# A change to a kernel

A Trainium2 kernel in raw Bass. Each change is traced through the code before it is run; then its result is given, and at the end why.

## The inputs

From the reference program:

~~~python
D_MODEL = 1024
BATCH = 1
SEQ = 512
DEPTH = 1
MIX_WIDTH = D_MODEL
CONV_CH = MIX_WIDTH // 2
RWKV_CH = MIX_WIDTH - CONV_CH
RWKV_HEAD = 64
RWKV_HEADS = RWKV_CH // RWKV_HEAD
CONV_WIDTH = 31
LORA_W = 64
LORA_A = 64
LORA_G = 128
RWKV_PROJ = 3 * RWKV_CH + LORA_W + LORA_A + LORA_G
IN_PROJ = 2 * CONV_CH + RWKV_PROJ
RWKV_SPLITS = [RWKV_CH, 2 * RWKV_CH, 3 * RWKV_CH, 3 * RWKV_CH + LORA_W, 3 * RWKV_CH + LORA_W + LORA_A]
PEER_HEADS = 8
PEER_NKEYS = 128
PEER_EXPERTS = PEER_NKEYS * PEER_NKEYS
PEER_DQ = 256
PEER_TOPK = 16
PEER_CHUNK = 128
RMS_EPS = 1e-6
LN_EPS = 1e-5
GN_EPS = 64e-5
F32 = jnp.float32
DEPTH_2 = 2
N_A = DEPTH_2 // 2
N_B = DEPTH_2 - N_A
DIFF_HEADS = 8
DIFF_HEAD_DIM = 64
DIFF_V_DIM = 2 * DIFF_HEAD_DIM
DIFF_QK_WIDTH = DIFF_HEADS * 2 * DIFF_HEAD_DIM
DIFF_V_WIDTH = DIFF_HEADS * DIFF_V_DIM
MLA_HEADS = 8
MLA_NOPE = 128
MLA_ROPE = 64
MLA_V = 128
Q_LORA = 384
KV_LORA = 256
D_FF = 4 * D_MODEL
ROPE_THETA = 10000.0
EPS = 1e-6
SUBLN_EPS = 1e-5
def setup_inputs(seed=0):
    out = dict(first_inputs(seed))
    for name, value in second_inputs(seed + 1).items():
        if name != "x":
            out[name + "_2"] = value
    return out
def setup_inputs(seed=0):
    import zlib
    import numpy as np
    out = dict(_drawn_inputs(seed))
    spreads = {}
    factors = {'norm_mix_g': 4.313,
     'conv_ln_w': 4.015,
     'conv_ln_b': 3.507,
     'rwkv_a0': 3.829,
     'rwkv_k_k': 2.708,
     'rwkv_k_a': 2.687,
     'rwkv_gn_w': 7.374,
     'rwkv_gn_b': 3.138,
     'norm_ffn_g': 8.0,
     'attn_norm_g_2': 3.04,
     'lambda_q2_2': 8.0,
     'lambda_k2_2': 6.97,
     'subln_g_2': 4.493,
     'kv_in_norm_g_2': 8.0,
     'kv_norm_g_2': 8.0,
     'q_norm_g_2': 8.0,
     'mlp_norm_g_2': 2.766,
     'final_norm_g_2': 8.018,
     'lambda_q1_2': 6.306,
     'lambda_k1_2': 3.106}
    for name, (base, spread) in spreads.items():
        noise = np.random.default_rng([zlib.crc32(name.encode()), seed]).standard_normal(out[name].shape)
        drawn = base * np.exp(spread * noise) if base else spread * noise
        out[name] = __import__('jax').numpy.asarray(drawn.astype(out[name].dtype))
    for name, factor in factors.items():
        out[name] = (out[name] * factor).astype(out[name].dtype)
    return out
~~~

## The kernel

This version passes the check below. Parts that the changes do not touch are left out, as marked.

~~~python
from contextlib import ExitStack
import itertools
import math
import numpy as np
import concourse.bass as bass
from concourse import mybir
F32 = mybir.dt.float32
F32R = mybir.dt.float32r
U32 = mybir.dt.uint32
ALU = mybir.AluOpType
ACT = mybir.ActivationFunctionType
AX = mybir.AxisListType.X
# ... lines 13 to 49 left out
    same = (r // 64) == (c // 64)
# ... lines 51 to 67 left out
TILES = {"ada_w": (2048, 24, 8), "w_in": (2048, 11, 8), "w_out": (2048, 4, 8), "peer_w_q": (2048, 8, 8),
# ... lines 69 to 89 left out
    def tick(self, name, key=None, by=1):
        self.n[name] = self.n.get(name, 0) + by
        if key is not None:
            self.mark(name, key)
        return self.sem(name), by
    def mark(self, name, key):
        at = (name, key)
        assert not self.sure or self.value[at] == self.n[name], at
        self.value[at] = self.n[name]
    def at(self, name, key):
        return self.sem(name), self.value[(name, key)] if self.sure else 1
    def last(self, name, back=0):
        return self.sem(name), max(self.n.get(name, 0) - back, 0)
# ... lines 103 to 130 left out
def split_slots(plan):
    last, before = {4: None, 5: None, 6: None, 7: None}, {}
    keys = [k for k in plan if len(k) == 3]
    for key in keys:
# ... lines 135 to 139 left out
        slot = min(slots, key=lambda s: -1 if last[s] is None else plan[last[s]][0])
        before[key], last[slot] = last[slot], key
        plan[key] = plan[key][0:2] + (slot,)
    return before
class Net:
    def __init__(self, nc, ctx, dram):
        self.nc, self.d = nc, dram
        self.count = c = Counts(nc, ctx)
        self.tick, self.mark, self.at, self.last = c.tick, c.mark, c.at, c.last
# ... lines 149 to 151 left out
        self.spot, self.turn = {}, 0
        self.used, self.emptied = {}, {}
        self.place_of, self.nbank, self.banks, self.freed = {}, 0, NBANK, [()] * NBANK
        base, total = 16512, COLS
        def plain(name, a0, a1):
            return nc.alloc_sbuf_tensor_at(name, [128, a1 - a0], F32, offset=base + 4 * a0)
        self.ps = ctx.enter_context(nc.psum_tensor("ps", [128, NBANK, 512], F32))
# ... lines 159 to 161 left out
        at = 4096 + NC1
        self.vec = m[:, at:at + NVEC]
        self.modv = m[:, at + NVEC:at + NVEC + 48]
        self.small = m[:, at + NVEC + 48:at + NVEC + 304]
# ... lines 166 to 184 left out
        self.A = [(self.uh[:, k, :], self.ul[:, k, :]) for k in range(8)]
# ... lines 186 to 188 left out
    def C(self, name):
        a = CCOL[name]
        return self.const[:, a:a + 128] if a < NC1 else self.masks[:, a - NC1:a - NC1 + 128]
# ... lines 192 to 202 left out
        before, self.freed[b], self.place_of[tile] = self.freed[b], freed, b
# ... lines 204 to 214 left out
    def sp_load(self, e, key):
        name, i = key[0:2]
        width, slot = TILES[name][0], self.plan[key][1]
        before = self.before(key, 1)
# ... lines 219 to 223 left out
    def act_hi(self, e, key):
        n, slot, h = self.plan[key]
        width = TILES[key[0]][0]
        e.wait_ge(*self.at(f"raw{slot}", key))
        before = self.before(key, 2)
# ... lines 229 to 231 left out
    def pool_lo(self, e, key):
        n, slot, h = self.plan[key]
# ... lines 234 to 243 left out
    def pe_gemm(self, e, name, chunks, x, ready, S, freed, first=None):
# ... lines 245 to 264 left out
        b, before = self.bank(tile, freed)
# ... lines 266 to 273 left out
            e.tensor_scalar(self.rtmp[:, 128 * i:128 * i + 128], self.C("ident"), stat[:, i:i + 1], None,
                            ALU.mult).then_inc(*self.tick(S, (tile, i)))
    def pe_spread(self, e, tile, S, diagonals, freed):
        b, before = self.bank(tile, freed)
# ... lines 278 to 285 left out
        b, before = self.bank(tile, freed)
# ... lines 287 to 301 left out
                          stat[:, 8 * i:8 * i + 8].unsqueeze(2).broadcast_to([128, 8, 64])).then_inc(*self.tick(S, (tile, "row", i)))
    def pe_head_rows(self, e, R, tile, S, dve, freed):
        at = []
        for q in range(4):
            b, before = self.bank((tile, "bank", q), freed(q))
# ... lines 307 to 310 left out
            e.wait_ge(*self.at(dve, (tile, "row", i)))
# ... lines 312 to 324 left out
        b, before = self.bank(tile, freed)
# ... lines 326 to 340 left out
        b, before = self.bank(tile, freed)
        for f in before:
            e.wait_ge(*self.at(*f))
        at = 0
# ... lines 345 to 352 left out
        for row, ready in rows:
# ... lines 354 to 362 left out
        at = 0
# ... lines 364 to 394 left out
        S, D_ = "mix_act", "mix_dve"
# ... lines 396 to 405 left out
        e.activation(r, r, ACT.Sqrt, bias=0.0, scale=1.0).then_inc(*self.tick(S, "root"))
# ... lines 407 to 431 left out
        S = "mix_pool"
# ... lines 433 to 448 left out
        S, A_, P_ = "mix_dve", "mix_act", "mix_pe"
# ... lines 450 to 457 left out
            e.tensor_tensor(self.gel[0], self.gel[0], self.gel[1 + i % 2], ALU.add).then_inc(*self.tick(S, ("sq", i)))
# ... lines 459 to 462 left out
        e.tensor_copy(r, self.bk("sums")[:, 0:4]).then_inc(*self.tick(S, "sums"))
# ... lines 464 to 532 left out
        S, D_ = "mix_pe", "mix_dve"
# ... lines 534 to 551 left out
    def pe_prep(self, e):
        S, A_, D_ = "prep_pe", "prep_act", "prep_dve"
        lo, sq = fmat(self.half(6)[:, 0:1024]), fmat(self.half(18))
        R = [self.half(17)[:, 0:512], self.half(17)[:, 512:1024]]
        def row(*chunks):
            parts = []
            for c in chunks:
                slot = self.plan[("ada_w", c)][1]
# ... lines 560 to 599 left out
    def act_prep(self, e):
        S, D_, P_ = "prep_act", "prep_dve", "prep_pe"
        h = self.half
        k_, lo, g, conv = fmat(h(10)), fmat(h(6)[:, 0:1024]), fmat(h(5)), fmat(h(8))
        sg, cum, a, pd, pi, sq = (fmat(h(i)) for i in (11, 12, 13, 15, 16, 18))
# ... lines 605 to 626 left out
        e.activation(stat, stat, ACT.Sqrt, bias=0.0, scale=1.0).then_inc(*self.tick(S, "root"))
        e.wait_ge(*self.at(D_, "cum"))
        e.activation(pi, cum, ACT.Exp, bias=0.0, scale=CDECAY).then_inc(*self.tick(S, "pi"))
        e.activation(sg, sg, ACT.Exp, bias=0.0, scale=-CDECAY).then_inc(*self.tick(S, "pp"))
        e.activation(pd, cum, ACT.Exp, bias=0.0, scale=-CDECAY).then_inc(*self.tick(S, "pd"))
        self.mark(S, "end")
    def pool_prep(self, e):
        S = "prep_pool"
# ... lines 635 to 638 left out
    def dve_prep(self, e):
        S, A_, P_ = "prep_dve", "prep_act", "prep_pe"
# ... lines 641 to 644 left out
        R = [h(17)[:, 0:512], h(17)[:, 512:1024]]
# ... lines 646 to 653 left out
        row = self.rtmp[0:1, :]
# ... lines 655 to 707 left out
        self.st = [self.half(18)[:, 0:512], self.half(18)[:, 512:1024]]
# ... lines 709 to 729 left out
    def blocks(self, src, dst, g):
# ... lines 731 to 736 left out
        b, before = self.bank(tile, freed)
# ... lines 738 to 745 left out
        D_, A_, G_ = "chunk_dve", "chunk_act", "chunk_pool"
# ... lines 747 to 790 left out
        S, P_ = "chunk_act", "chunk_pe"
# ... lines 792 to 821 left out
        S, P_, D_ = "chunk_pool", "chunk_pe", "chunk_dve"
# ... lines 823 to 845 left out
        S, P_ = "chunk_dve", "chunk_pe"
# ... lines 847 to 871 left out
            e.tensor_tensor(m4(X[:, c]), m4(X[:, c]), bc(self.C("ident")), ALU.add).then_inc(*self.tick(S))
            e.tensor_tensor(m4(XT[:, c]), m4(MT[:, c]), bc(self.C("t1")), ALU.mult).then_inc(*self.tick(S))
            e.wait_ge(*self.last(S))
            e.tensor_tensor(m4(XT[:, c]), m4(XT[:, c]), bc(self.C("ident")),
                            ALU.add).then_inc(*self.tick(S, (g, "X", 1, cc)))
# ... lines 877 to 900 left out
    def pe_run(self, e, g):
        D_, A_ = "chunk_dve", "chunk_act"
        Ab, Rb, TB, TK, TV, XT, NT, RBT, RKT = self.sets[g % 2]
        m4, ident = self.m4, self.C("ident")
# ... lines 905 to 927 left out
        S, P_ = "chunk_act", "chunk_pe"
# ... lines 929 to 942 left out
        S, P_ = "chunk_dve", "chunk_pe"
# ... lines 944 to 976 left out
        S = "chunk_pe"
# ... lines 978 to 985 left out
        S = "chunk_pool"
# ... lines 987 to 994 left out
        S = "chunk_dve"
# ... lines 996 to 1002 left out
        S, D_ = "chunk_pe", "chunk_dve"
        conv, x2 = fmat(self.half(8)), self.shared[5]
        b, before = self.bank("cmean", (D_, "cmean"))
# ... lines 1006 to 1019 left out
    def act_conv_norm(self, e):
        S, D_ = "chunk_act", "chunk_dve"
        conv, x2 = fmat(self.half(8)), self.shared[5]
        sq, mu = x2[:, 0:512], x2[:, 512:1024]
# ... lines 1024 to 1032 left out
        e.activation(stat, stat, ACT.Sqrt, bias=0.0, scale=1.0).then_inc(*self.tick(S, "croot"))
# ... lines 1034 to 1039 left out
    def dve_conv_norm(self, e):
        S, P_, A_ = "chunk_dve", "chunk_pe", "chunk_act"
        conv, x2 = fmat(self.half(8)), self.shared[5]
        sq, mu, stat = x2[:, 0:512], x2[:, 512:1024], self.small[:, 236:240]
# ... lines 1044 to 1078 left out
    def pe_out(self, e):
        S, D_, A_ = "out_pe", "out_dve", "out_act"
        sq, R = fmat(self.half(10)), [self.half(2)[:, 0:512], self.half(2)[:, 512:1024]]
# ... lines 1082 to 1094 left out
    def act_out(self, e):
        S, D_, P_ = "out_act", "out_dve", "out_pe"
        sq, yc, conv = fmat(self.half(10)), fmat(self.half(1)), fmat(self.half(8))
# ... lines 1098 to 1107 left out
        e.activation(stat, stat, ACT.Sqrt, bias=0.0, scale=1.0).then_inc(*self.tick(S, "root"))
# ... lines 1109 to 1121 left out
        S, A_, P_ = "out_dve", "out_act", "out_pe"
# ... lines 1123 to 1162 left out
    def act_before_norm(self, e, j, S, D_, x_done, dst=None, gain=None, second=None, ready=()):
# ... lines 1164 to 1181 left out
    def dve_before_norm(self, e, j, S, A_, dst=None, gain=None, two=False):
# ... lines 1183 to 1228 left out
        self.sums = [un[:, 6144 + 1024 * i:7168 + 1024 * i] for i in range(2)]
# ... lines 1230 to 1281 left out
        S, D_, A_ = "peer_pe", "peer_dve", "peer_act"
# ... lines 1283 to 1311 left out
        S, D_, P_ = "peer_act", "peer_dve", "peer_pe"
# ... lines 1313 to 1317 left out
        e.activation(r, r, ACT.Sqrt, bias=0.0, scale=1.0).then_inc(*self.tick(S, "root"))
# ... lines 1319 to 1339 left out
        S = "peer_pool"
# ... lines 1341 to 1349 left out
        S, A_, P_ = "peer_dve", "peer_act", "peer_pe"
# ... lines 1351 to 1384 left out
        S, D_, A_ = "peer_pe", "peer_dve", "peer_act"
# ... lines 1386 to 1412 left out
        S, P_, D_ = "peer_act", "peer_pe", "peer_dve"
# ... lines 1414 to 1449 left out
        S, P_, A_ = "peer_dve", "peer_pe", "peer_act"
# ... lines 1451 to 1469 left out
        S, P_, A_ = "peer_dve", "peer_pe", "peer_act"
# ... lines 1471 to 1513 left out
        S = "peer_pool"
        lows = [k for k in self.keys if len(k) == 3]
        at = 0
# ... lines 1517 to 1543 left out
        S, D_, A_ = "peer_pe", "peer_dve", "peer_act"
# ... lines 1545 to 1562 left out
        S = "peer_pe"
# ... lines 1564 to 1574 left out
        S, D_, P_ = "peer_act", "peer_dve", "peer_pe"
# ... lines 1576 to 1599 left out
        S, c, k = "peer_act", slice(n % 128, n % 128 + 1), n % 128
# ... lines 1601 to 1618 left out
        S, A_, P_ = "peer_dve", "peer_act", "peer_pe"
# ... lines 1620 to 1636 left out
    def dve_dot(self, e, n):
        S, r = "peer_dve", self.row_of(n)
# ... lines 1639 to 1647 left out
        e.scalar_tensor_tensor(out=self.junk[n % 2 if n < 256 else 1], in0=self.rows[r][:, 0:1024], scalar=1.0, in1=xn,
                               op0=ALU.mult, op1=ALU.mult,
                               accum_out=self.dots[:, n % 128:n % 128 + 1]).then_inc(*self.tick(S, ("dot", n)))
# ... lines 1651 to 1656 left out
    def tail_tiles(self):
        def plain(name, at, n):
            return self.nc.alloc_sbuf_tensor_at(name, [128, n], F32, offset=16512 + 4 * at)[:, :]
# ... lines 1660 to 1674 left out
        B, A = (cols(split(f"ts{i}", a, 4096), 256) for i, a in enumerate((t, u)))
        for h in range(2):
            H = Half(h, slice(256 * h, 256 * h + 256))
            H.B, H.A = ([(x[:, k, :], x[:, 8 + k, :]) for k in range(8)] for x in (B, A))
            H.gel = [plain(f"gel{h}{i}", gel + 256 * i, 256) for i in range(4)]
            H.diag, H.rs = plain(f"diag{h}", A_TMP, 256), plain(f"rs{h}", A_TMP + 256, 256)
            H.q, H.k = cols(plain(f"q{h}", w, 2048), 256), cols(plain(f"k{h}", w + 2048, 2048), 256)
            H.v = cols(plain(f"v{h}", w + 4096, 2048), 1024)
            H.o = cols(plain(f"o{h}", t, 2048), 256)
            H.rc, H.rsin = plain(f"rc{h}", t + 2048, 256), plain(f"rsin{h}", t + 2304, 256)
            H.tmps = [plain(f"tmp{h}{i}", t + 2560 + 256 * i, 256) for i in range(4)]
            H.sq = [plain(f"sq{h}{i}", t + 3584 + 256 * i, 256) for i in range(2)]
            wide = 256 + 256 * h
            H.wide = wide
# ... lines 1689 to 1694 stand in the diff
            H.kpe = plain(f"kpe{h}", w + 5888, 256)
            H.qn, H.qr = cols(plain(f"qn{h}", t, 2048), 256), cols(plain(f"qr{h}", t + 2048, 1024), 256)
            H.ccq = [plain(f"ccq{h}{i}", t + 3072 + 256 * i, 256) for i in range(3)]
# ... lines 1698 to 1703 stand in the diff
        self.kA, self.vA = cols(plain("ka", ring, 2048), 256), cols(plain("va", ring + 2048, 2048), 1024)
        self.knA, self.vmA = cols(plain("kna", ring + 4096, 2048), 256), cols(plain("vma", ring + 6144, 2048), 1024)
        self.krA = cols(plain("kra", un + 4096, 512), 256)
    def slot(self, tile, freed):
        b, before = self.bank(tile, freed)
        return self.ps[:, b, :], before
    def bh(self, tile, n=256):
        return self.ps[:, self.place_of.get(tile, 0), 0:n]
# ... lines 1712 to 1716 left out
    def tail_gemm(self, e, H, name, x, ready, S, freed, each=None):
        width, n, nk = TILES[name]
        cw = width // nk
        for c in range(n):
            key = (name, c, H.h)
            wh, wl = self.parts(key, cw)
            e.wait_ge(*self.at("lo", key))
            for j in range(c * (cw // 128), (c + 1) * (cw // 128)):
                s = slice(128 * j - c * cw, 128 * j - c * cw + 128)
                o, before = self.slot((S, name, j), freed(j))
                for f in before:
                    e.wait_ge(*self.at(*f))
                for k in range(nk):
                    if ready is not None and j == 0:
                        e.wait_ge(*self.at(*ready(k)))
                    for i, (l, r) in enumerate(self.terms(wh[:, k, s], wl[:, k, s], *x(k))):
                        ins = e.matmul(o[:, 0:256], l, r, start=k == 0 and i == 0, stop=k == nk - 1 and i == 2)
                ins.then_inc(*self.tick(S, (name, j)))
                self.used[key] = (S, (name, j))
                if each is not None:
                    each(j)
                yield nk / 8
            self.spot[key] = self.turn
    def tail_sums(self, e, acc, tile, S, freed):
        o, before = self.slot(tile, freed)
# ... lines 1742 to 1748 left out
        o, before = self.slot(tile, freed)
# ... lines 1750 to 1752 left out
    def act_root(self, e, tile, P_, at, S, root, dim, eps, dst=None, n=256):
        x = self.bh(tile, n)
        e.wait_ge(*self.at(P_, at))
        e.activation(x if dst is None else dst, x, ACT.Sqrt, bias=self.eps(eps), scale=1.0 / dim).then_inc(*self.tick(S, root))
# ... lines 1757 to 1860 left out
    def attention(self, H, scores, softmaxed, turn, meet):
        blocks = [(hh, qb) for hh in range(8) for qb in (2 * H.h, 2 * H.h + 1)]
        for n in range(len(blocks) + 3):
            if n < 16:
                scores(n, *blocks[n])
            if 1 <= n <= 16:
                softmaxed(n - 1, *blocks[n - 1])
            if 2 <= n <= 17:
                turn(n - 2, *blocks[n - 2])
            if n >= 3:
# ... lines 1871 to 1878 stand in the diff
        o, before = self.slot((S, "turn", n), (A_, ("turn", n)))
        for f in before:
            e.wait_ge(*self.at(*f))
        e.wait_ge(*self.at(D_, ("soft", n)))
        for kb in range(qb + 1):
            ins = e.transpose(o[:, 128 * kb:128 * kb + 128], a[:, 128 * kb:128 * kb + 128], self.C("ident"))
        ins.then_inc(*self.tick(S, ("turn", n)))
    def act_turn(self, e, S, n, qb, aT, P_):
        e.wait_ge(*self.at(P_, ("turn", n)))
        e.copy(aT[:, 0:128 * (qb + 1)], self.bh((P_, "turn", n), 128 * (qb + 1))).then_inc(*self.tick(S, ("turn", n)))
    def pe_meet(self, e, H, S, n, hh, qb, vA, v, aT, A_, freed):
# ... lines 1890 to 1892 left out
        e.wait_ge(*self.at(A_, ("turn", n)))
# ... lines 1894 to 1897 left out
        ins.then_inc(*self.tick(S, ("meet", n)))
# ... lines 1899 to 1939 left out
    def pe_diff(self, e, H):
# ... lines 1941 to 1962 left out
        def scores(n, hh, qb):
            w, qs = 128 * (qb + 1), self.queries(H, qb)
            own = 256 * h
            for c in range(2):
                p = slice(64 * c, 64 * c + 64)
                o, freed = self.slot((S, "score", n, c), (A_, ("exp", n, c)))
                for f in freed:
                    e.wait_ge(*self.at(*f))
                if n == 0 and c == 0:
                    e.wait_ge(*self.at(D_, ("roped", 15)))
                    if h:
                        e.wait_ge(*self.at("ld_ka", 0))
                if h:
                    e.matmul(o[:, 0:256], H.q[p, hh, qs], self.kA[p, hh, :], start=True, stop=True)
                e.matmul(o[:, own:w], H.q[p, hh, qs], H.k[p, hh, 0:w - own], start=True, stop=False)
                e.matmul(o[:, 128 * qb:w], self.C("ident"), self.C("causal"), start=False,
                         stop=True).then_inc(*self.tick(S, ("score", n, c)))
        def turn(n, hh, qb):
            self.pe_turn(e, S, n, qb, H.E[n % 4], A_, D_)
        def meet(n, hh, qb):
            if n == 0:
                e.wait_ge(*self.at(D_, ("w_v", 3, 0)))
                e.wait_ge(*self.at(A_, ("w_v", 3, 1)))
# ... lines 1986 to 1992 stand in the diff
            e.wait_ge(*self.at(*f))
        for hh in range(8):
            e.wait_ge(*self.at(A_, ("sq", hh)))
            ins = e.matmul(o[0:8, 0:256], self.one_of_8(hh), H.q[:, hh, :], start=hh == 0, stop=hh == 7)
        ins.then_inc(*self.tick(S, "sub"))
        for pair in range(4):
            o, freed = self.slot((S, "sub", pair), (D_, ("o", 2 * pair + 1)))
# ... lines 2000 to 2008 left out
    def act_diff(self, e, H):
        h, small = H.h, self.small
        S, D_, P_ = f"diff{h}_act", f"diff{h}_dve", f"diff{h}_pe"
        if h == 0:
            lp = small[:, 100:102]
            e.wait_ge(*self.at(P_, "lambda"))
            e.activation(lp, self.bh("lambda", 2), ACT.Exp, bias=0.0, scale=1.0).then_inc(*self.tick(S, "lambda"))
# ... lines 2016 to 2027 left out
        for c in range(4):
# ... lines 2029 to 2032 left out
            e.activation(H.v[:, 1, 256 * c:256 * c + 256], self.bh((P_, "w_v", c, 1)), ACT.Identity, bias=0.0,
                         scale=small[:, 245:246]).then_inc(*self.tick(S, ("w_v", c, 1)))
            self.act_ahead(e, "w_v", 2 * c + 1, h)
            yield 1
        if h == 0:
            e.wait_ge(*self.at(D_, ("w_v", 3, 0)))
            e.wait_ge(*self.at(S, ("w_v", 3, 1)))
            e.dma_start(self.d["kept_kv"][0], H.k.rearrange("p k n -> p (k n)")).then_inc(*self.tick("st_ka", 0, 16))
            e.dma_start(self.d["kept_kv"][1], H.v.rearrange("p k n -> p (k n)")).then_inc(*self.tick("st_va", 0, 16))
        def scores(n, hh, qb):
            w, ee = 128 * (qb + 1), H.E[n % 4]
            for c in range(2):
                st = small[:, 104 + 8 * (n % 4) + 4 * c:108 + 8 * (n % 4) + 4 * c]
                if n == 0 and c == 0:
                    e.wait_ge(*self.at(P_, ("w_v", 3, 1)))
                if n >= 4 and c == 0:
                    e.wait_ge(*self.at(P_, ("turn", n - 4)))
                e.wait_ge(*self.at(D_, ("max", n, c)))
                e.activation(ee[:, H.wide * c:H.wide * c + w], self.bh((P_, "score", n, c), w), ACT.Exp, bias=st[:, 1:2],
                             scale=0.125, accum_out=st[:, 2:3]).then_inc(*self.tick(S, ("exp", n, c)))
        def turn(n, hh, qb):
            if n >= 4:
                e.wait_ge(*self.at(P_, ("meet", n - 4)))
            self.act_turn(e, S, n, qb, H.aT[n % 4], P_)
        def meet(n, hh, qb):
            e.wait_ge(*self.at(P_, ("meet", n)))
            e.copy(H.o[:, hh, self.queries(H, qb)], self.bh((P_, "meet", n), 128)).then_inc(*self.tick(S, ("o", n)))
# ... lines 2060 to 2066 stand in the diff
        e.activation(r, r, ACT.Sqrt, bias=self.eps(1)[0:8, :], scale=1.0 / 128).then_inc(*self.tick(S, "sub"))
        for hh in range(8):
            e.wait_ge(*self.at(D_, ("o", hh)))
            e.copy(H.A[hh][0], H.o[:, hh, :]).then_inc(*self.tick(S, ("uh", hh)))
        yield from self.act_residual(e, H, S, D_, P_, "w_o_a", self.gain("mlp_norm_g_2"))
    def act_residual(self, e, H, S, D_, P_, name, gain):
        for j in range(8):
# ... lines 2074 to 2080 left out
    def dve_residual(self, e, H, S, A_, P_, name, gain):
        self.mark(S, "before")
        for j in range(8):
            x = self.xT[:, j, H.hs]
            e.wait_ge(*self.at(P_, (name, j)))
            e.tensor_tensor(x, x, self.bh((P_, name, j)), ALU.add).then_inc(*self.tick(S, ("x", j)))
# ... lines 2087 to 2090 left out
    def dve_diff(self, e, H):
        h, small = H.h, self.small
        S, A_, P_ = f"diff{h}_dve", f"diff{h}_act", f"diff{h}_pe"
        lp, nl, sg8 = small[:, 100:102], small[:, 102:103], small[:, 103:104]
# ... lines 2095 to 2123 left out
        for c in range(4):
            yield 1
            e.wait_ge(*self.at(P_, ("w_v", c, 0)))
            e.tensor_scalar(H.v[:, 0, 256 * c:256 * c + 256], self.bh((P_, "w_v", c, 0)), small[:, 244:245], None,
                            ALU.mult).then_inc(*self.tick(S, ("w_v", c, 0)))
            yield 1
        def scores(n, hh, qb):
            w = 128 * (qb + 1)
            for c in range(2):
                st = small[:, 104 + 8 * (n % 4) + 4 * c:108 + 8 * (n % 4) + 4 * c]
                e.wait_ge(*self.at(P_, ("score", n, c)))
                e.tensor_reduce(st[:, 0:1], self.bh((P_, "score", n, c), w), AX, ALU.max).then_inc(*self.tick(S))
                e.wait_ge(*self.last(S))
                e.tensor_scalar(st[:, 1:2], st[:, 0:1], -0.125, None, ALU.mult).then_inc(*self.tick(S, ("max", n, c)))
        def softmaxed(n, hh, qb):
            w, ee, wide = 128 * (qb + 1), H.E[n % 4], H.wide
            s0 = small[:, 104 + 8 * (n % 4):108 + 8 * (n % 4)]
            s1 = small[:, 108 + 8 * (n % 4):112 + 8 * (n % 4)]
            e.wait_ge(*self.at(A_, ("exp", n, 1)))
            e.reciprocal(s0[:, 3:4], s0[:, 2:3]).then_inc(*self.tick(S))
            e.reciprocal(s1[:, 3:4], s1[:, 2:3]).then_inc(*self.tick(S))
            e.wait_ge(*self.last(S))
            e.tensor_scalar(s1[:, 3:4], s1[:, 3:4], nl, None, ALU.mult).then_inc(*self.tick(S))
            e.wait_ge(*self.last(S))
            e.tensor_scalar(ee[:, wide:wide + w], ee[:, wide:wide + w], s1[:, 3:4], None, ALU.mult).then_inc(*self.tick(S))
# ... lines 2149 to 2155 stand in the diff
        def normed(hh):
            o, r = H.o[:, hh, :], self.bh((P_, "sub", hh // 2), 512)
            e.wait_ge(*self.at(P_, ("sub", hh // 2)))
            e.scalar_tensor_tensor(out=o, in0=o, scalar=sg8, in1=r[:, 256 * (hh % 2):256 * (hh % 2) + 256], op0=ALU.mult,
                                   op1=ALU.mult).then_inc(*self.tick(S, ("o", hh)))
        def low(hh):
            e.wait_ge(*self.at(A_, ("uh", hh)))
            e.tensor_tensor(H.A[hh][1], H.o[:, hh, :], H.A[hh][0].bitcast(F32),
                            ALU.subtract).then_inc(*self.tick(S, ("ul", hh)))
# ... lines 2165 to 2177 left out
    def mlp_of(self, H, i):
        st, before = f"mlp{i}{H.h}", ("diff", "mla")[i] + f"{H.h}_dve"
        return st, before, f"w_up_{i}", f"w_down_{i}", (H.B, self.gain("kv_in_norm_g_2")) if i == 0 else (None, None)
    def pe_mlp(self, e, H, i):
        st, before, up, down, _ = self.mlp_of(H, i)
# ... lines 2183 to 2294 left out
    def pe_mla(self, e, H):
# ... lines 2296 to 2323 left out
        def scores(n, hh, qb):
            w, qs, own = 128 * (qb + 1), self.queries(H, qb), 256 * h
            o, freed = self.slot((S, "score", n), (A_, ("exp", n)))
            for f in freed:
                e.wait_ge(*self.at(*f))
            e.wait_ge(*self.at(A_ if hh % 2 else D_, ("qn", hh)))
            if n == 0:
                e.wait_ge(*self.at(D_, ("roped", 3)))
                e.wait_ge(*self.at(A_, ("ukv_v", 1, 1)))
                if h:
                    e.wait_ge(*self.at("ld_kna", 0))
                    e.wait_ge(*self.at("ld_kra", 0))
            if h:
                e.matmul(o[:, 0:256], H.qn[:, hh, qs], self.knA[:, hh, :], start=True, stop=False)
                e.matmul(o[:, 0:256], H.qr[:, hh // 2, qs], self.krA[:, hh % 2, :], start=False, stop=True)
            e.matmul(o[:, own:w], H.qn[:, hh, qs], H.kn[:, hh, 0:w - own], start=True, stop=False)
            e.matmul(o[:, own:w], H.qr[:, hh // 2, qs], H.kr[:, hh % 2, 0:w - own], start=False, stop=False)
            e.matmul(o[:, 128 * qb:w], self.C("ident"), self.C("causal"), start=False,
                     stop=True).then_inc(*self.tick(S, ("score", n)))
        def turn(n, hh, qb):
            self.pe_turn(e, S, n, qb, H.mE[n % 4], A_, D_)
        def meet(n, hh, qb):
# ... lines 2346 to 2353 stand in the diff
        S, D_, P_ = f"mla{h}_act", f"mla{h}_dve", f"mla{h}_pe"
        g2 = self.gain("attn_norm_g_2", 8)
        def following(j):
            e.activation(H.A[j][0], self.xT[:, j, H.hs], ACT.Identity, bias=0.0,
                         scale=g2(j)).then_inc(*self.tick(S, ("next", j)))
        def squares(tile, cc):
            for i in range(len(cc)):
                e.activation(H.gel[1 + i % 2] if i else H.gel[0], cc[i], ACT.Square, bias=0.0,
                             scale=1.0).then_inc(*self.tick(S, (tile, "sq", i)))
        def highs(tile, n, first):
            for i in range(n):
                e.wait_ge(*self.at(D_, (tile, "y", i)))
                e.copy(H.A[first + i][0], H.gel[i]).then_inc(*self.tick(S, (tile, "uh", i)))
# ... lines 2367 to 2415 left out
        for j in range(8):
            e.wait_ge(*self.at(P_, ("uq_n", j)))
            if j % 2:
                e.copy(H.qn[:, j, :], self.bh((P_, "uq_n", j))).then_inc(*self.tick(S, ("qn", j)))
                self.act_ahead(e, "uq_n", j // 2, h)
            yield 0.375
        e.wait_ge(*self.at(D_, ("roped", 3)))
        if h == 0:
            e.wait_ge(*self.at(S, ("qn", 7)))
            e.dma_start(self.d["kept_kv"][2], H.kn.rearrange("p k n -> p (k n)")).then_inc(*self.tick("st_kna", 0, 16))
            e.dma_start(self.d["kept_kv"][3], H.vm.rearrange("p k n -> p (k n)")).then_inc(*self.tick("st_vma", 0, 16))
            e.dma_start(self.d["kept_kr"], H.kr.rearrange("p k n -> p (k n)")).then_inc(*self.tick("st_kra", 0, 16))
        yield 1
        def scores(n, hh, qb):
            w, st = 128 * (qb + 1), small[:, 104 + 4 * (n % 4):108 + 4 * (n % 4)]
            if n >= 4:
                e.wait_ge(*self.at(P_, ("turn", n - 4)))
            e.wait_ge(*self.at(D_, ("max", n)))
            e.activation(H.mE[n % 4][:, 0:w], self.bh((P_, "score", n), w), ACT.Exp, bias=st[:, 1:2],
                         scale=192.0 ** -0.5, accum_out=st[:, 2:3]).then_inc(*self.tick(S, ("exp", n)))
        def turn(n, hh, qb):
            if n >= 4:
                e.wait_ge(*self.at(P_, ("meet", n - 4)))
            self.act_turn(e, S, n, qb, H.maT[n % 4], P_)
        def meet(n, hh, qb):
# ... lines 2441 to 2447 stand in the diff
        S, A_, P_ = f"mla{h}_dve", f"mla{h}_act", f"mla{h}_pe"
        g2 = self.gain("attn_norm_g_2", 8)
        def following(j):
            hi, lo = H.A[j]
            e.wait_ge(*self.at(A_, ("next", j)))
            e.scalar_tensor_tensor(out=lo, in0=self.xT[:, j, H.hs], scalar=g2(j), in1=hi.bitcast(F32), op0=ALU.mult,
                                   op1=ALU.subtract).then_inc(*self.tick(S, ("next", j)))
        def add(tile, n):
            for i in range(1, n):
                e.wait_ge(*self.at(A_, (tile, "sq", i)))
                e.wait_ge(*self.last(S))
                e.tensor_tensor(H.gel[0], H.gel[0], H.gel[1 + i % 2], ALU.add).then_inc(*self.tick(S, (tile, "sq") if i == n - 1 else None))
        def scaled(tile, cc, gain):
            r = self.bh((P_, tile, "sums"))
            e.wait_ge(*self.at(A_, (tile, "root")))
            e.reciprocal(r, r).then_inc(*self.tick(S))
# ... lines 2464 to 2467 left out
        def lows(tile, n, first):
            for i in range(n):
                hi, lo = H.A[first + i]
                e.wait_ge(*self.at(A_, (tile, "uh", i)))
                e.tensor_tensor(lo, H.gel[i], hi.bitcast(F32), ALU.subtract).then_inc(*self.tick(S, (tile, "ul", i)))
# ... lines 2473 to 2511 left out
        for c in range(2):
# ... lines 2513 to 2517 left out
            if c == 0:
# ... lines 2519 to 2521 left out
                e.tensor_copy(H.kr[64:128, 1, :], H.kpe[64:128, :]).then_inc(*self.tick(S))
# ... lines 2523 to 2525 left out
        for j in range(8):
            if j % 2 == 0:
                e.wait_ge(*self.at(P_, ("uq_n", j)))
                e.tensor_copy(H.qn[:, j, :], self.bh((P_, "uq_n", j))).then_inc(*self.tick(S, ("qn", j)))
# ... lines 2530 to 2533 left out
        def scores(n, hh, qb):
            w, st = 128 * (qb + 1), small[:, 104 + 4 * (n % 4):108 + 4 * (n % 4)]
            e.wait_ge(*self.at(P_, ("score", n)))
            e.tensor_reduce(st[:, 0:1], self.bh((P_, "score", n), w), AX, ALU.max).then_inc(*self.tick(S))
            e.wait_ge(*self.last(S))
            e.tensor_scalar(st[:, 1:2], st[:, 0:1], -(192.0 ** -0.5), None, ALU.mult).then_inc(*self.tick(S, ("max", n)))
        def softmaxed(n, hh, qb):
            w, st, ee = 128 * (qb + 1), small[:, 104 + 4 * (n % 4):108 + 4 * (n % 4)], H.mE[n % 4]
            e.wait_ge(*self.at(A_, ("exp", n)))
            e.reciprocal(st[:, 3:4], st[:, 2:3]).then_inc(*self.tick(S))
            e.wait_ge(*self.last(S))
            e.tensor_scalar(ee[:, 0:w], ee[:, 0:w], st[:, 3:4], None, ALU.mult).then_inc(*self.tick(S, ("soft", n)))
        def meet(n, hh, qb):
            hi, lo = H.A[hh]
            qs = self.queries(H, qb)
# ... lines 2549 to 2555 stand in the diff
        self.pe_norm_sums(e, H, S, (D_, ("y", 7)), f"mlp1{H.h}_dve")
        yield 2
        yield 2
    def act_final(self, e, H):
        P_ = f"final{H.h}_pe"
        self.act_root(e, (P_, "sums"), P_, "sums", f"final{H.h}_act", "root", D, 0)
        yield 4
    def dve_final(self, e, H):
# ... lines 2564 to 2567 left out
        e.reciprocal(r, r).then_inc(*self.tick(S))
# ... lines 2569 to 2675 left out
def build(nc, dram, out):
    with ExitStack() as ctx:
# ... lines 2678 to 2687 left out
        block = ctx.enter_context(nc.Block())
# ... lines 2689 to 2755 left out
~~~

## The check

Each version is built for the chip and then run in the instruction-level simulator with its race detector on. The run must end, and the outputs must be finite and agree with the reference within bounds. A version can fail by a data race, a semaphore race, a deadlock, NaN or inf, wrong values, a read of memory that it has not written, or a refusal by the build. The simulator fills memory that was never written with NaN and refuses most reads of bytes that still belong to an earlier tile.

## Change 1, to the kernel above

~~~diff
--- before.py
+++ after.py
@@ -1689,6 +1689,7 @@
             H.E = [plain(f"e{h}{i}", u + 2 * wide * i, 2 * wide) for i in range(4)]
             aT = un + 4608 if h else t + 2560
             H.aT = [plain(f"at{h}{i}", aT + wide * i, wide) for i in range(4)]
+            H.aT2 = [plain(f"ap{h}{i}", aT + 512 * i, 384) for i in range(2)]
             H.kn, H.vm = cols(plain(f"kn{h}", w, 2048), 256), cols(plain(f"vm{h}", w + 2048, 2048), 1024)
             H.kr, H.cc = cols(plain(f"kr{h}", w + 4096, 512), 256), cols(plain(f"cc{h}", w + 4608, 768), 256)
             H.mrc, H.mrsin = plain(f"mrc{h}", w + 5376, 256), plain(f"mrsin{h}", w + 5632, 256)
@@ -1698,6 +1699,7 @@
             H.mtmps = [plain(f"mtmp{h}{i}", t + 3072 + 256 * i, 256) for i in range(2)]
             aT = un + 4608 if h else t + 3072
             H.maT = [plain(f"mat{h}{i}", aT + wide * i, wide) for i in range(4)]
+            H.maT2 = [plain(f"map{h}{i}", aT + 512 * i, 384) for i in range(2)]
             H.mE = [plain(f"me{h}{i}", gel + wide * i, wide) for i in range(4)]
             halves.append(H)
         self.halves = halves
@@ -1871,8 +1873,42 @@
                 meet(n - 3, *blocks[n - 3])
             yield 1.2
     @staticmethod
-    def nothing(n, hh, qb):
+    def nothing(*block):
         return None
+    def pairs(self, scores, softmaxed, turn, meet):
+        for n in range(11):
+            if n < 8:
+                scores(n)
+            if 1 <= n <= 8:
+                softmaxed(n - 1)
+            if 2 <= n <= 9:
+                turn(n - 2)
+            if n >= 3:
+                meet(n - 3)
+            yield 2.4
+    def pe_pair_turn(self, e, S, n, blocks, A_, D_):
+        o, before = self.slot((S, "turn", n), (A_, ("turn", n)))
+        for f in before:
+            e.wait_ge(*self.at(*f))
+        e.wait_ge(*self.at(D_, ("soft", n)))
+        for i, a in enumerate((blocks[0][:, 0:128], blocks[1][:, 0:128], blocks[1][:, 128:256])):
+            ins = e.transpose(o[:, 128 * i:128 * i + 128], a, self.C("ident"))
+        ins.then_inc(*self.tick(S, ("turn", n)))
+    def act_pair_turn(self, e, S, n, aT, P_):
+        if n >= 2:
+            e.wait_ge(*self.at(P_, ("meet", n - 2)))
+        e.wait_ge(*self.at(P_, ("turn", n)))
+        e.copy(aT, self.bh((P_, "turn", n), 384)).then_inc(*self.tick(S, ("turn", n)))
+    def pe_pair_meet(self, e, S, n, v, aT, A_, freed):
+        o, before = self.slot((S, "meet", n), freed)
+        for f in before:
+            e.wait_ge(*self.at(*f))
+        e.wait_ge(*self.at(A_, ("turn", n)))
+        for q, kb in ((0, 0), (1, 0), (1, 1)):
+            c = 128 * (q + kb)
+            ins = e.matmul(o[:, 128 * q:128 * q + 128], v[:, kb, 128 * n:128 * n + 128], aT[:, c:c + 128], start=kb == 0,
+                           stop=kb == q)
+        ins.then_inc(*self.tick(S, ("meet", n)))
     def queries(self, H, qb):
         return slice(128 * (qb - 2 * H.h), 128 * (qb - 2 * H.h) + 128)
     def pe_turn(self, e, S, n, qb, a, A_, D_):
@@ -1986,7 +2022,30 @@
                 if h:
                     e.wait_ge(*self.at("ld_va", 0))
             self.pe_meet(e, H, S, n, hh, qb, self.vA, H.v, H.aT[n % 4], A_, (A_, ("o", n)))
-        yield from self.attention(H, scores, self.nothing, turn, meet)
+        def pair_scores(n):
+            for c in range(2):
+                p = slice(64 * c, 64 * c + 64)
+                o, freed = self.slot((S, "score", n, c), (A_, ("exp", n, c)))
+                for f in freed:
+                    e.wait_ge(*self.at(*f))
+                if n == 0 and c == 0:
+                    e.wait_ge(*self.at(D_, ("roped", 15)))
+                for qb in range(2):
+                    w, at = 128 * (qb + 1), 128 * qb
+                    e.matmul(o[:, at:at + w], H.q[p, n, 128 * qb:128 * qb + 128], H.k[p, n, 0:w], start=True, stop=False)
+                    ins = e.matmul(o[:, at + 128 * qb:at + w], self.C("ident"), self.C("causal"), start=False, stop=True)
+                ins.then_inc(*self.tick(S, ("score", n, c)))
+        def pair_turn(n):
+            self.pe_pair_turn(e, S, n, H.E[2 * (n % 2):2 * (n % 2) + 2], A_, D_)
+        def pair_meet(n):
+            if n == 0:
+                e.wait_ge(*self.at(D_, ("w_v", 3, 0)))
+                e.wait_ge(*self.at(A_, ("w_v", 3, 1)))
+            self.pe_pair_meet(e, S, n, H.v, H.aT2[n % 2], A_, (A_, ("o", n)))
+        if h:
+            yield from self.attention(H, scores, self.nothing, turn, meet)
+        else:
+            yield from self.pairs(pair_scores, self.nothing, pair_turn, pair_meet)
         yield 2
         o, freed = self.slot((S, "sub"), (D_, "sub"))
         for f in freed:
@@ -2060,7 +2119,30 @@
             if qb % 2:
                 e.wait_ge(*self.last(S))
                 e.activation(H.q[:, hh, :], H.o[:, hh, :], ACT.Square, bias=0.0, scale=1.0).then_inc(*self.tick(S, ("sq", hh)))
-        yield from self.attention(H, scores, self.nothing, turn, meet)
+        def pair_scores(n):
+            if n == 0:
+                e.wait_ge(*self.at(P_, ("w_v", 3, 1)))
+            if n >= 2:
+                e.wait_ge(*self.at(P_, ("turn", n - 2)))
+            e.wait_ge(*self.at(D_, ("max", n)))
+            st = small[:, 104 + 16 * (n % 2):120 + 16 * (n % 2)]
+            for c in range(2):
+                for qb in range(2):
+                    w, at, i = 128 * (qb + 1), 128 * qb, 8 * c + 4 * qb
+                    e.activation(H.E[2 * (n % 2) + qb][:, 256 * c:256 * c + w],
+                                 self.bh((P_, "score", n, c), at + w)[:, at:at + w], ACT.Exp, bias=st[:, i + 1:i + 2], scale=0.125,
+                                 accum_out=st[:, i + 2:i + 3]).then_inc(*self.tick(S, ("exp", n, c) if qb else None))
+        def pair_turn(n):
+            self.act_pair_turn(e, S, n, H.aT2[n % 2], P_)
+        def pair_meet(n):
+            e.wait_ge(*self.at(P_, ("meet", n)))
+            e.copy(H.o[:, n, :], self.bh((P_, "meet", n))).then_inc(*self.tick(S, ("o", n)))
+            e.wait_ge(*self.last(S))
+            e.activation(H.q[:, n, :], H.o[:, n, :], ACT.Square, bias=0.0, scale=1.0).then_inc(*self.tick(S, ("sq", n)))
+        if h:
+            yield from self.attention(H, scores, self.nothing, turn, meet)
+        else:
+            yield from self.pairs(pair_scores, self.nothing, pair_turn, pair_meet)
         yield 2
         r = self.bh((P_, "sub"))[0:8, :]
         e.wait_ge(*self.at(P_, "sub"))
@@ -2149,7 +2231,34 @@
             e.wait_ge(*self.last(S))
             e.scalar_tensor_tensor(out=ee[:, 0:w], in0=ee[:, 0:w], scalar=s0[:, 3:4], in1=ee[:, wide:wide + w], op0=ALU.mult,
                                    op1=ALU.add).then_inc(*self.tick(S, ("soft", n)))
-        yield from self.attention(H, scores, softmaxed, self.nothing, self.nothing)
+        def pair_scores(n):
+            st = small[:, 104 + 16 * (n % 2):120 + 16 * (n % 2)].rearrange("p (g k) -> p g k", k=4)
+            for c in range(2):
+                e.wait_ge(*self.at(P_, ("score", n, c)))
+                for qb in range(2):
+                    w, at = 128 * (qb + 1), 128 * qb
+                    e.tensor_reduce(st[:, 2 * c + qb, 0:1], self.bh((P_, "score", n, c), at + w)[:, at:at + w], AX,
+                                    ALU.max).then_inc(*self.tick(S))
+            e.wait_ge(*self.last(S))
+            e.tensor_scalar(st[:, :, 1], st[:, :, 0], -0.125, None, ALU.mult).then_inc(*self.tick(S, ("max", n)))
+        def pair_softmaxed(n):
+            st = small[:, 104 + 16 * (n % 2):120 + 16 * (n % 2)].rearrange("p (c q k) -> p c q k", q=2, k=4)
+            blocks = [(qb, 128 * (qb + 1), H.E[2 * (n % 2) + qb]) for qb in range(2)]
+            e.wait_ge(*self.at(A_, ("exp", n, 1)))
+            e.reciprocal(st[:, :, :, 3], st[:, :, :, 2]).then_inc(*self.tick(S))
+            e.wait_ge(*self.last(S))
+            e.tensor_scalar(st[:, 1, :, 3], st[:, 1, :, 3], nl, None, ALU.mult).then_inc(*self.tick(S))
+            e.wait_ge(*self.last(S))
+            for qb, w, ee in blocks:
+                e.tensor_scalar(ee[:, 256:256 + w], ee[:, 256:256 + w], st[:, 1, qb, 3:4], None, ALU.mult).then_inc(*self.tick(S))
+            for qb, w, ee in blocks:
+                e.wait_ge(*self.last(S, 1 - qb))
+                e.scalar_tensor_tensor(out=ee[:, 0:w], in0=ee[:, 0:w], scalar=st[:, 0, qb, 3:4], in1=ee[:, 256:256 + w],
+                                       op0=ALU.mult, op1=ALU.add).then_inc(*self.tick(S, ("soft", n) if qb else None))
+        if h:
+            yield from self.attention(H, scores, softmaxed, self.nothing, self.nothing)
+        else:
+            yield from self.pairs(pair_scores, pair_softmaxed, self.nothing, self.nothing)
         yield 2
         e.wait_ge(*self.at(A_, "sub"))
         e.reciprocal(H.diag[0:8, :], self.bh((P_, "sub"))[0:8, :]).then_inc(*self.tick(S, "sub"))
@@ -2346,8 +2455,29 @@
             if n == 0 and h:
                 e.wait_ge(*self.at("ld_vma", 0))
             self.pe_meet(e, H, S, n, hh, qb, self.vmA, H.vm, H.maT[n % 4], A_, (D_, ("put", n)))
-        yield from self.attention(H, scores, self.nothing, turn, meet)
-        yield from self.tail_gemm(e, H, "w_o_b", lambda k: H.A[k], lambda k: (D_, ("put", 2 * k + 1)), S,
+        def pair_scores(n):
+            o, freed = self.slot((S, "score", n), (A_, ("exp", n)))
+            for f in freed:
+                e.wait_ge(*self.at(*f))
+            e.wait_ge(*self.at(A_ if n % 2 else D_, ("qn", n)))
+            if n == 0:
+                e.wait_ge(*self.at(D_, ("roped", 3)))
+                e.wait_ge(*self.at(A_, ("ukv_v", 1, 1)))
+            for qb in range(2):
+                w, at, qs = 128 * (qb + 1), 128 * qb, slice(128 * qb, 128 * qb + 128)
+                e.matmul(o[:, at:at + w], H.qn[:, n, qs], H.kn[:, n, 0:w], start=True, stop=False)
+                e.matmul(o[:, at:at + w], H.qr[:, n // 2, qs], H.kr[:, n % 2, 0:w], start=False, stop=False)
+                ins = e.matmul(o[:, at + 128 * qb:at + w], self.C("ident"), self.C("causal"), start=False, stop=True)
+            ins.then_inc(*self.tick(S, ("score", n)))
+        def pair_turn(n):
+            self.pe_pair_turn(e, S, n, H.mE[2 * (n % 2):2 * (n % 2) + 2], A_, D_)
+        def pair_meet(n):
+            self.pe_pair_meet(e, S, n, H.vm, H.maT2[n % 2], A_, (D_, ("put", n)))
+        if h:
+            yield from self.attention(H, scores, self.nothing, turn, meet)
+        else:
+            yield from self.pairs(pair_scores, self.nothing, pair_turn, pair_meet)
+        yield from self.tail_gemm(e, H, "w_o_b", lambda k: H.A[k], lambda k: (D_, ("put", 2 * k + 1 if h else k)), S,
                                   lambda j: (D_, ("x", j)))
     def act_mla(self, e, H):
         h, small = H.h, self.small
@@ -2441,7 +2571,25 @@
             e.wait_ge(*self.at(P_, ("meet", n)))
             e.copy(H.A[hh][0][:, self.queries(H, qb)],
                    self.bh((P_, "meet", n), 128)).then_inc(*self.tick(S, ("put", n)))
-        yield from self.attention(H, scores, self.nothing, turn, meet)
+        def pair_scores(n):
+            st = small[:, 104 + 8 * (n % 2):112 + 8 * (n % 2)]
+            if n >= 2:
+                e.wait_ge(*self.at(P_, ("turn", n - 2)))
+            e.wait_ge(*self.at(D_, ("max", n)))
+            for qb in range(2):
+                w, at = 128 * (qb + 1), 128 * qb
+                e.activation(H.mE[2 * (n % 2) + qb][:, 0:w], self.bh((P_, "score", n), at + w)[:, at:at + w], ACT.Exp,
+                             bias=st[:, 4 * qb + 1:4 * qb + 2], scale=192.0 ** -0.5,
+                             accum_out=st[:, 4 * qb + 2:4 * qb + 3]).then_inc(*self.tick(S, ("exp", n) if qb else None))
+        def pair_turn(n):
+            self.act_pair_turn(e, S, n, H.maT2[n % 2], P_)
+        def pair_meet(n):
+            e.wait_ge(*self.at(P_, ("meet", n)))
+            e.copy(H.A[n][0], self.bh((P_, "meet", n))).then_inc(*self.tick(S, ("put", n)))
+        if h:
+            yield from self.attention(H, scores, self.nothing, turn, meet)
+        else:
+            yield from self.pairs(pair_scores, self.nothing, pair_turn, pair_meet)
         yield from self.act_residual(e, H, S, D_, P_, "w_o_b", self.gain("mlp_norm_g_2", 8))
     def dve_mla(self, e, H):
         h, small, cc, rms = H.h, self.small, H.cc, H.gel[3]
@@ -2549,7 +2697,32 @@
             e.wait_ge(*self.at(A_, ("put", n)))
             e.tensor_tensor(lo[:, qs], self.bh((P_, "meet", n), 128), hi[:, qs].bitcast(F32),
                             ALU.subtract).then_inc(*self.tick(S, ("put", n)))
-        yield from self.attention(H, scores, softmaxed, self.nothing, meet)
+        def pair_scores(n):
+            st = small[:, 104 + 8 * (n % 2):112 + 8 * (n % 2)].rearrange("p (q k) -> p q k", k=4)
+            e.wait_ge(*self.at(P_, ("score", n)))
+            for qb in range(2):
+                w, at = 128 * (qb + 1), 128 * qb
+                e.tensor_reduce(st[:, qb, 0:1], self.bh((P_, "score", n), at + w)[:, at:at + w], AX,
+                                ALU.max).then_inc(*self.tick(S))
+            e.wait_ge(*self.last(S))
+            e.tensor_scalar(st[:, :, 1], st[:, :, 0], -(192.0 ** -0.5), None, ALU.mult).then_inc(*self.tick(S, ("max", n)))
+        def pair_softmaxed(n):
+            st = small[:, 104 + 8 * (n % 2):112 + 8 * (n % 2)].rearrange("p (q k) -> p q k", k=4)
+            e.wait_ge(*self.at(A_, ("exp", n)))
+            e.reciprocal(st[:, :, 3], st[:, :, 2]).then_inc(*self.tick(S))
+            e.wait_ge(*self.last(S))
+            for qb in range(2):
+                w, ee = 128 * (qb + 1), H.mE[2 * (n % 2) + qb]
+                e.tensor_scalar(ee[:, 0:w], ee[:, 0:w], st[:, qb, 3:4], None,
+                                ALU.mult).then_inc(*self.tick(S, ("soft", n) if qb else None))
+        def pair_meet(n):
+            e.wait_ge(*self.at(A_, ("put", n)))
+            e.tensor_tensor(H.A[n][1], self.bh((P_, "meet", n)), H.A[n][0].bitcast(F32),
+                            ALU.subtract).then_inc(*self.tick(S, ("put", n)))
+        if h:
+            yield from self.attention(H, scores, softmaxed, self.nothing, meet)
+        else:
+            yield from self.pairs(pair_scores, pair_softmaxed, self.nothing, pair_meet)
         yield from self.dve_residual(e, H, S, A_, P_, "w_o_b", self.gain("mlp_norm_g_2", 8))
     def pe_final(self, e, H):
         S, D_ = f"final{H.h}_pe", f"final{H.h}_dve"
~~~

### Trace

1. The hunks in order.
 - Tiles: `H.aT2` (two of 384 columns at `aT + 512 * i`) and `H.maT2` (the same over `maT`).
 - Shared methods: `nothing(*block)`, `pairs` (11 steps, `yield 2.4`), `pe_pair_turn`, `act_pair_turn`, `pe_pair_meet`.
 - `pe_diff`, `act_diff`, `dve_diff`: for `h == 0`, one step per head with both query blocks; score banks hold 384 columns, E tiles are `2*(n%2)+qb`, statistics are 16 columns from `104+16*(n%2)`.
 - `pe_mla`, `act_mla`, `dve_mla`: the same with one score bank per head, 8 statistics columns, `mE`, `maT2`, and the `w_o_b` ready key `k`.
 - Half 1 keeps `attention`.

2. Space. For h=0, `wide = 256`. Old `aT` covers t+2560 to t+3584; `aT2` covers t+2560..2944 and t+3072..3456, inside it. Old `maT` covers t+3072..4096; `maT2` covers t+3072..3456 and t+3584..3968, inside. For h=1 the names are allocated but unused, ending at aT+896 where the old tiles end at aT+2048. No growth.

3. Old occupants. `H.tmps` overlaps `aT2`; can ACT's turn 0 overwrite a rope temporary in use? Turn 0 waits on PE `("turn",0)`, which waits on `("soft",0)`, a DVE count after the rope work, since PE score 0 already waited on `("roped",15)`. For `maT2`, `mtmps` and `ccq` lie below; the chain through `("roped",3)` and `("soft",0)` is the same. `mE[3]` is `gel[3]` (`rms`) and is now first written at pair 1 rather than block 3; the write waits on `("max",1)`, a DVE count after everything that DVE issued before attention. Other readers of `rms`, if any, are in left-out lines.

4. PE score bank, diff. qb=0: at=0, w=128, columns 0:128, causal on 0:128. qb=1: at=128, w=256, columns 128:384, causal on 256:384, which is the diagonal key block. 384 fp32 fit a 512-column bank. The second group has `start=True` in the same bank: does it damage the first? The Trainium skill says that `first_mm` clears bits over the bank but not data, and that only groups open at once are harmed. Group qb=0 has had its causal matmul before qb=1 starts, and MATMULs complete in order. Within qb=1 the causal add finds bits set by its own first matmul. Closed. MLA has three matmuls per group with `start` True, False, False, and is likewise sequential.

5. DVE statistics, diff. `st` has 4 groups of 4, group `2*c+qb`. n=0 uses 104..120, n=1 120..136, n=2 104..120 again; the old maximum was also 136. Four reduces, `wait_ge(last)`, then one strided multiply of column 0 into column 1, ticking `("max",n)`. The reduce reads `bh(..., at+w)[:, at:at+w]`: 0:128 and 128:384, matching PE. ACT reads bias `8*c+4*qb+1` and accumulates into `+2`, the same groups. The softmax view `(c q k)` puts c first, so `st[:,1,qb,3]` is column 8+4qb+3, matching.

6. Statistics reuse. At n=2 DVE rewrites group 0. DVE ran `pair_softmaxed(0)` in step 1, which waited on `("exp",0,1)`, so ACT has read biases of n=0. ACT's accumulations at n=2 wait on `("max",2)`, a count that includes the reciprocal of n=0. No interleaved access to one set is unordered, even taking each strided operand as its whole span.

7. DVE softmax chain. Reciprocal over [128,2,2]; wait; multiply `[:,1,:,3]` by `nl`; wait; two multiplies of `ee[:,256:256+w]`. Let these have counts N+1 and N+2. For qb=0 `last(S, 1)` is N+1, exactly the multiply of its own tile. It ticks N+3; for qb=1 `last(S, 0)` is N+3, which covers N+2. Is `("soft",n)` at N+4 enough for both? A count of N+4 on one semaphore needs all four increments. Closed. MLA scales each tile once after its reciprocal wait, and `("soft",n)` is the second tick.

8. E tiles. E is 512 wide: c=0 at 0:w, c=1 at 256:256+w with w at most 256; no overlap. n=0 uses E[0], E[1]; n=1 E[2], E[3]; n=2 E[0] again, after `wait_ge(P_, ("turn", 0))`. That turn waited on soft 0, the last DVE access. `mE` is 256 wide and holds w=256. First-write safety at n=0 keeps the `("w_v",3,1)` wait.

9. Turn and meet. Transposes go to 0:128 (block 0), 128:256 and 256:384 (block 1, kb 0 and 1). ACT copies 384 columns. Meet takes `c = 128*(q+kb)`: 0, 128, 256, the same three. Flags: (0,0) start and stop; (1,0) start; (1,1) stop. Output columns 0:128 and 128:256, value rows `v[:, kb, 128*n:...]`, n=7 ending at 1024. `start` at q=1 clears bits only, and q=0 is finished. `aT2[n%2]` reuse waits on `("meet", n-2)`.

10. Could the shorter reuse distance make a cycle? ACT step n waits on PE `turn(n-2)`, issued in PE step n after `scores(n)`. That turn needs soft(n-2), from DVE step n-1, which needs exp(n-2), ACT step n-2. ACT `turn(n-2)` in step n needs meet(n-4), PE step n-1. All point backwards, except for PE's bank wait. A step opens score, score, turn, meet; the turn's bank would have to be held by score n of the same step to close a loop, which needs a rotation of under three banks. `NBANK` and the selection in `bank` stand in left-out lines, but the old step already had score banks of the next blocks alive with turn and meet. For other work interleaved, ACT step n already depended on PE's bank waits for score n. Nothing printed closes a loop. First trips: n=0 scores only, n=1 scores plus softmaxed(0), n=2 turn(0), n=3 meet(0). Last: n=10 meet(7). Yields agree on all three engines.

11. Score and meet bank release. `("exp",n,c)` ticks on qb=1 of each c, after both ACT reads; DVE's reads precede it through `("max",n)`, which also keeps DVE and ACT off one bank at once. Diff meet is freed by ACT `("o",n)`; MLA meet by DVE `("put",n)`, which waits on ACT's put. ACT's squares into `H.q[:, n, :]` follow exp(n), hence PE's reads of that head.

12. Keys. Diff ticks `("sq",n)` for 0..7, which PE `sub` waits on. `w_o_b` for h=0 waits on `("put", k)`, k 0..7, each covering the full 256 columns of `H.A[k]`; h=1 keeps `2*k+1`. Does any left-out line still name block 15 of half 0? None printed does; this cannot be settled from the page.

13. Operands. Each new instruction uses an operation and dtype already used at these tiles; ACT and DVE write only fp32 SBUF or the `H.A` halves as before, with at most one PSUM input. Transposes use fp32 and `ident`.

14. Weighing. No certain fault appears. The riskiest new access is ACT overwriting `H.E[0]` at n=2, closed by `e.wait_ge(*self.at(P_, ("turn", n - 2)))`; the remaining risk is unseen keys or bank rotation. The forecast is a pass.

Verdict before the run: it passes the check (chance of passing: 87 in 100).

### Result

The version passed the check. It also gave the right result on a Trainium2 chip.

## Why change 1 passed

A near version failed with a data race:

~~~text
PsumBankConflict: PSUM bank conflict (core 0): PE WRITE(ps) and the earlier PE WRITE(ps) both use PSUM bank 3, partitions 0-31, and nothing orders them: the earlier instruction is PE instruction #3638 and engine PE is only synchronized with PE instructions through #3586. PSUM collision: two Tensor Engine matmuls from different row tiles (stationary operands at SBUF partitions 0 and 64, tiling mode 64x128) write the same PSUM bank quadrant (partitions 0-127 and 0-127) without ordering. The PE array runs different row tiles of one tiling mode concurrently; on trn2 this is NRT error 1004 (PSUM_COLLISION) at 4 or more fp32 columns per matmul and silently wrong sums at 1-2 columns.
[cut]
~~~

From that version to this one (the hunks that bear on the fault; 2 others are left out):

~~~diff
--- before.py
+++ after.py
@@ -2024,16 +2024,16 @@
             self.pe_meet(e, H, S, n, hh, qb, self.vA, H.v, H.aT[n % 4], A_, (A_, ("o", n)))
         def pair_scores(n):
-            for qb in range(2):
-                w = 128 * (qb + 1)
-                o, freed = self.slot((S, "score", n, qb), (A_, ("exp", n, qb)))
+            for c in range(2):
+                p = slice(64 * c, 64 * c + 64)
+                o, freed = self.slot((S, "score", n, c), (A_, ("exp", n, c)))
                 for f in freed:
                     e.wait_ge(*self.at(*f))
-                if n == 0 and qb == 0:
+                if n == 0 and c == 0:
                     e.wait_ge(*self.at(D_, ("roped", 15)))
-                for c in range(2):
-                    p = slice(64 * c, 64 * c + 64)
-                    e.matmul(o[:, w * c:w * c + w], H.q[p, n, 128 * qb:128 * qb + 128], H.k[p, n, 0:w], start=True, stop=False)
-                    ins = e.matmul(o[:, w * c + 128 * qb:w * c + w], self.C("ident"), self.C("causal"), start=False, stop=True)
-                ins.then_inc(*self.tick(S, ("score", n, qb)))
+                for qb in range(2):
+                    w, at = 128 * (qb + 1), 128 * qb
+                    e.matmul(o[:, at:at + w], H.q[p, n, 128 * qb:128 * qb + 128], H.k[p, n, 0:w], start=True, stop=False)
+                    ins = e.matmul(o[:, at + 128 * qb:at + w], self.C("ident"), self.C("causal"), start=False, stop=True)
+                ins.then_inc(*self.tick(S, ("score", n, c)))
         def pair_turn(n):
             self.pe_pair_turn(e, S, n, H.E[2 * (n % 2):2 * (n % 2) + 2], A_, D_)
~~~

The place most easily broken is `pair_scores` in `pe_diff`. `p = slice(64 * c, 64 * c + 64)` puts the stationary `H.q[p, ...]` on partitions 0-63 for `c` 0 and 64-127 for `c` 1, so the two are different row tiles, which the PE array runs concurrently. `o, freed = self.slot((S, "score", n, c), (A_, ("exp", n, c)))` stands inside the `c` loop, so each row tile has its own score slot. The `qb` loop inside it adds only matmuls of the same row tile, plus full-height `ident` ones.

The near version took one slot per `qb` and wrote both `c` into it, at `o[:, w * c:w * c + w]`. Its message names the two writes to bank 3 from partitions 0 and 64 in mode 64x128; for the detector the `ident` matmul between them did not order them.

The rule comes from the message and from the Trainium skill's PSUM page, which agree: different row tiles of one tiling mode must not write one bank and quadrant unordered. Disjoint columns do not help. The near version on a chip: not run. The unchanged `scores`, which half 0 used before, also takes a slot per `c`. Reuse of a bank by a later head is guarded by the `freed` waits; `bank` itself is left out.

The trace in hindsight. The forecast was right, but no step closed the real risk. Step 4 tested the score bank for `start` flags and in-order completion; row tiles at partitions 0 and 64 were never considered, and program order does not protect them. Step 3 is loosely worded, and holds only if its "below" means underneath, in the same columns; as lower addresses it is false: "For `maT2`, `mtmps` and `ccq` lie below". `mtmps` spans t+3072 to t+3584 and `ccq` t+3072 to t+3840, both overlapping `maT2` (t+3072..3456 and t+3584..3968). The `("roped",3)` and `("soft",0)` chain is what orders `mtmps`; the `ccq` readers are in left-out lines. Step 10 leaned on the unseen `bank` and `NBANK`, and step 12 on unseen keys; the pass settles that neither failed here.

To carry over. When matmuls are regrouped so that several share a PSUM bank, check the start partitions of their stationary operands: row tiles of one tiling mode at partitions 0 and 64 that write the same quadrant need separate banks, or a wait or an explicit drain between them, even on disjoint columns and, for the detector, with a full-height matmul between them.
